# A change to a kernel

A Trainium2 kernel in Tile. Each change is traced through the code before it is run; then its result is given, and at the end why.

## The inputs

From the reference program:

~~~python
D_MODEL = 1024
BATCH = 1
SEQ = 2048
DEPTH = 1
DEC_BATCH = 1
DEC_SEQ = 32
PAST_LEN = 512
CHUNK = 64
HEAD_DIM = 64
A_HEADS = 4
A_WIDTH = A_HEADS * HEAD_DIM
CONV_W = 4
LRU_C = 8.0
B_HEADS = 4
B_WIDTH = B_HEADS * HEAD_DIM
C_HEADS = 8
C_KV_HEADS = 2
C_GROUP = C_HEADS // C_KV_HEADS
C_WIDTH = C_HEADS * HEAD_DIM
C_KV_WIDTH = C_KV_HEADS * HEAD_DIM
WINDOW = 128
D_MIX = A_WIDTH + B_WIDTH + C_WIDTH
IN_SIZES = (A_WIDTH, A_WIDTH, B_WIDTH, B_WIDTH, B_WIDTH, B_WIDTH, C_WIDTH, C_KV_WIDTH, C_KV_WIDTH)
D_IN = sum(IN_SIZES)
D_FF = -(-8 * D_MODEL // (3 * 256)) * 256
ALPHA = (2.0 * DEPTH) ** 0.25
BETA = (8.0 * DEPTH) ** -0.25
LN_EPS = 1e-5
NEG = -1e30
kernel_name = 'hybrid_stream_rglru_retention_swa_step'
_first_inputs = setup_inputs
_narrow_inputs = setup_inputs
~~~

The reference program's inputs, by name, type and shape:

~~~text
x_prompt: float32 [1, 2048, 1024]
x_sample: float32 [1, 32, 1024]
state_conv: float32 [1, 1, 3, 256]
state_lru: float32 [1, 1, 256]
state_ret: float32 [1, 1, 4, 64, 64]
cache_k: float32 [1, 1, 128, 2, 64]
cache_v: float32 [1, 1, 128, 2, 64]
ln_in_g: float32 [1024]
ln_in_b: float32 [1024]
w_in: float32 [1, 1024, 2304]
conv_w: float32 [1, 4, 256]
conv_b: float32 [1, 256]
w_rg_a: float32 [1, 4, 64, 64]
b_rg_a: float32 [1, 256]
w_rg_x: float32 [1, 4, 64, 64]
b_rg_x: float32 [1, 256]
lru_lambda: float32 [1, 256]
ret_gn_g: float32 [1, 256]
ret_gn_b: float32 [1, 256]
sinks: float32 [1, 8]
w_out: float32 [1, 1024, 1024]
ln1_g: float32 [1, 1024]
ln1_b: float32 [1, 1024]
w_gate: float32 [1, 1024, 2816]
w_up: float32 [1, 1024, 2816]
w_down: float32 [1, 2816, 1024]
ln2_g: float32 [1, 1024]
ln2_b: float32 [1, 1024]
~~~

## The kernel

This version passes the check below. Parts that the changes do not touch are left out, as marked.

~~~python
from contextlib import ExitStack
import numpy as np
import concourse.bass as bass
import concourse.tile as tile
from concourse import mybir
from concourse._compat import with_exitstack
F32 = mybir.dt.float32
F32R = mybir.dt.float32r
AF = mybir.ActivationFunctionType
ALU = mybir.AluOpType
AXL = mybir.AxisListType
D = 1024
SEQ = 2048
DEC = 32
HD = 64
KT = D // 128
D_IN = 2304
D_FF = 2816
FT = D_FF // 128
WINDOW = 128
WARM = 5
ALPHA = float(np.float32(2.0 ** 0.25))
EPS = 1e-5
GELU_C = 0.7978845608028654
BLOCKS = (256, 384, 384, 384, 384, 256)
NBLK = len(BLOCKS)
START = tuple(int(x) for x in np.cumsum((0,) + BLOCKS[:-1])) + (256, 1152)
GROUPS = ((0, 22),)
GROUPS0 = ((0, 4), (4, 8), (8, 12), (12, 16), (16, 18), (18, 22))
NUNIT, NSTAGE = 3, 3
FIRST_SHARE, SHARE, LAST_SHARE = 1.4, 1.35, 1.0
GROUPSS = (((0, 3), (3, 6), (6, 9), (9, 12), (12, 15), (15, 17), (17, 19), (19, 22)),) * 2
AFTER = (1, 1)
HALF = 448
PART = 2 * HALF
NPART = 2
NPAIR = 7
NRAW = 6
SM = {}
# ... lines 40 to 45 left out
SM_W = _at
TB = {}
# ... lines 48 to 52 left out
TB_W = _at
def tables():
    t = np.zeros((128, TB_W), np.float64)
    def put(name, a):
        t[:a.shape[0], TB[name][0]:TB[name][1]] = a.reshape(a.shape[0], -1)
# ... lines 58 to 77 left out
def tile_hybrid_step(ctx: ExitStack, tc: tile.TileContext, io, outs):
    nc = tc.nc
    pe, act, dve, pool, sp = nc.tensor, nc.scalar, nc.vector, nc.gpsimd, nc.sync
    cst = ctx.enter_context(tc.tile_pool(name="cst", bufs=1))
    tk = ctx.enter_context(tc.tile_pool(name="tk", bufs=1))
    dr = ctx.enter_context(tc.tile_pool(name="dr", bufs=1, space=bass.MemoryType.DRAM))
    ctx.enter_context(tc.manual_schedule())
    pm = ctx.enter_context(tc.tile_pool(name="pm", bufs=1, space=bass.MemoryType.PSUM))
    lefts, rights = ctx.enter_context(ExitStack()), ctx.enter_context(ExitStack())
    fw = rights.enter_context(tc.tile_pool(name="fw", bufs=1, side="right"))
    fas = rights.enter_context(ExitStack())
    fa = fas.enter_context(tc.tile_pool(name="fa", bufs=1, side="right"))
    mx = lefts.enter_context(tc.tile_pool(name="mx", bufs=1))
    sb = lefts.enter_context(tc.tile_pool(name="sb", bufs=1))
    ps = lefts.enter_context(tc.tile_pool(name="ps", bufs=1, space=bass.MemoryType.PSUM))
    def mmbank():
        return pm.tile([128, 512], F32, name="mm", bufs=4)
    def sdbank():
        return ps.tile([128, 512], F32, name="sd", bufs=4)
    def ptok(b):
        return BLOCKS[b] if b < NBLK else PART
    def ncol(b):
        return ptok(b) + (DEC if b == 0 else 0)
    def ttiles(b):
        t = [(i * 128, 128) for i in range(ptok(b) // 128)]
        return t + ([(ptok(b), DEC)] if b == 0 else [])
    tok, arrived = {}, {}
    side, express, pace = {}, {}, {"rate": 1.5, "credit": 0.0, "turn": [], "twice": False, "factor": 1.0, "turns": 0}
    def row_tile():
        return tk.tile([128, D], F32, name="tok", bufs=11)
    def load_x(b, ts=(0, 1, 2)):
        for t, (c0, rows) in enumerate(ttiles(b)):
            if t not in ts:
                continue
            x = row_tile()
            if c0 < BLOCKS[b]:
                sp.dma_start(x, io["x"][START[b] + c0:START[b] + c0 + 128, :])
            else:
                sp.dma_start(x[:DEC, :], io["xs"])
            tok.setdefault(b, []).append(x)
        arrived[b] = pace["turns"] + 5
    rows1 = {}
    cols0 = dr.tile([128, KT, 256 + DEC], F32, name="cols0")
    cols1 = {(s, th, kh): dr.tile([128, 4, HALF], F32, name=f"cols{s}{th}{kh}")
             for s in range(NPART) for th in range(2) for kh in range(2)}
    def rows_of(b, t):
        key = (0, t) if b == 0 else START[b] // 128 + t
        if key not in rows1:
            rows1[key] = dr.tile([128, D], F32, name="rows" + "_".join(map(str, np.atleast_1d(key))))
        return rows1[key]
    def load_rows(b, ts):
        for t, (c0, rows) in enumerate(ttiles(b)):
            if t in ts:
                x = row_tile()
                sp.dma_start(x[:rows, :], rows_of(b, t)[:rows, :])
                tok.setdefault(b, []).append(x)
                arrived[b] = pace["turns"] + 5
    load_x(0, (0,))
    head = mx.tile([128, 144], F32, name="head")
    ident = head[:, :128]
    g_in, b_in = head[:, 128:136], head[:, 136:144]
    tb = mx.tile([128, TB_W], F32, name="tb")
    sm = mx.tile([128, SM_W], F32, name="sm")
    sp.dma_start(head, io["head"])
    mhalf = cst.tile([128, 4], F32, name="mhalf")
    pool.memset(mhalf, -0.5)
    warm = cst.tile([128, 1], F32, name="warm")
# ... lines 145 to 150 left out
    def T(n):
        return tb[:, TB[n][0]:TB[n][1]]
    def S(n):
        return sm[:, SM[n][0]:SM[n][1]]
# ... lines 155 to 165 left out
    def raw(u):
        return plan[u][0] in "OD" and plan[u][1] == 0
    kept = {}
    def keeps(u):
        kind, b, x = plan[u][:3]
        return kind in "WO" and b == 1 + (x % 2 == 0)
    def known(u):
        kind, b, x = plan[u][:3]
        return kind in "WO" and b > 1 + (x % 2 == 0)
    def unit_pair(u):
        pair = fw.tile([128, 2048], F32R, name="pair", bufs=NUNIT)
        whi[u], wlo[u] = pair[:, 0:1024], pair[:, 1024:2048]
        return pair
    def feed(i):
        while front["dma"] < min(len(plan), i + 6):
# ... lines 181 to 186 left out
            else:
# ... lines 188 to 190 left out
                staged[u] = fw.tile([128, 1024], F32, name="stage", bufs=NSTAGE)
                sp.dma_start(staged[u], plan[u][3])
            front["dma"] += 1
    def first_part(u, tile_=None):
        unit_pair(u)
        act.activation(whi[u], staged[u], AF.Copy)
        front["hi"] = u + 1
    def second_part(u, eng=dve):
        eng.tensor_tensor(wlo[u], staged[u], whi[u].bitcast(F32), op=ALU.subtract)
        pace["credit"] -= 1.25
        front["lo"] = u + 1
        if keeps(u):
            key = plan[u][0], plan[u][2]
            kept[key] = dr.tile([128, 2048], F32, name="kept%s%d" % key)
            for c, w in ((0, whi[u]), (1024, wlo[u])):
                later(lambda c=c, w=w: sp.dma_start(kept[key][:, c:c + 1024], w.bitcast(F32)))
    def split(i):
        while front["hi"] < min(front["dma"], i + NUNIT):
            first_part(front["hi"])
        while front["lo"] < min(front["hi"], i + 2):
            second_part(front["lo"])
    norming = []
    def start(name, gen, fast=0):
        side[name] = gen
        if fast:
            express[name] = fast
        else:
            pace["turn"].append(name)
    def advance(name):
        try:
            c = next(side[name])
            return 0.5 if c is None else c
        except StopIteration:
            del side[name]
            if not express.pop(name, 0):
                pace["turn"].remove(name)
            return 0.0
    def step():
        for name, n in list(express.items()):
            for _ in range(n):
                if name in side:
                    advance(name)
        pace["turns"] += 1
        pace["credit"] = min(pace["credit"], 1.0) + pace["rate"]
        for name in pace["turn"][:]:
            if pace["credit"] <= 0.0:
                break
            pace["turn"].remove(name)
            pace["turn"].append(name)
            pace["credit"] -= advance(name)
    def wait(turns):
        until = pace["turns"] + turns
        while pace["turns"] < until:
            yield 0.0
    def pipeline(gens, every):
        gens, active, n = list(gens), [], 0
        while gens or active:
            if gens and n % every == 0:
                active.append(gens.pop(0))
            cost = 0.0
            for g in active[:]:
                try:
                    c = next(g)
                    cost += 0.5 if c is None else c
                except StopIteration:
                    active.remove(g)
            n += 1
            yield cost
    def drain(*names):
        while any(n in side for n in names):
            before = len(side), norming[:]
            pace["turns"] += 1
            for n in names:
                if n in side:
                    advance(n)
            if norming and norming[0] not in names and (len(side), norming[:]) == before:
                advance(norming[0])
    late = []
    def later(fn):
        late.append(fn)
    def run_late():
        fs = late[:]
        late.clear()
        for f in fs:
            f()
    def bcast(name):
        t = row_tile()
        src = io[name]
        sp.dma_start(t, bass.AP(tensor=src.tensor, offset=src.offset, ap=[[0, 128], [1, D]]))
        return t
    def norm(name, b, g, be):
        while norming or len(tok.get(b, ())) < len(ttiles(b)) or pace["turns"] < arrived.get(b, 0):
            yield 0.0
        norming.append(name)
        n = len(ttiles(b))
        gt, bt = bcast(g), bcast(be)
        here = pace["turns"] + 4
        st = sb.tile([128, n, 2, 6], F32, name="ln_st", bufs=2)
        mv = sb.tile([128, n, 2], F32, name="ln_mv", bufs=2)
        rs = sb.tile([128, n], F32, name="ln_rs", bufs=2)
        def tile_(t, rows):
            x = tok[b][t][:rows, :]
            for i in range(2):
                dve.bn_stats(st[:rows, t, i, :], x[:, i * 512:(i + 1) * 512])
            dve.bn_aggr(mv[:rows, t, :], st[:rows, t])
            dve.tensor_scalar(rs[:rows, t:t + 1], mv[:rows, t, 1:2], EPS, None, op0=ALU.add)
            yield 1.75
            pool.tensor_tensor(rs[:rows, t:t + 1], rs[:rows, t:t + 1], mhalf[:rows, 0:1], op=ALU.pow)
            yield 0.1
            while pace["turns"] < here:
                yield 0.0
            dve.scalar_tensor_tensor(x, x, mv[:rows, t, 0:1], gt[:rows, :], op0=ALU.subtract, op1=ALU.mult)
            yield 1.35
            dve.scalar_tensor_tensor(x, x, rs[:rows, t:t + 1], bt[:rows, :], op0=ALU.mult, op1=ALU.add)
            yield 1.35
        yield from pipeline([tile_(t, rows) for t, (_, rows) in enumerate(ttiles(b))], 1)
        norming.clear()
    def gained(b):
        while norming:
            yield 0.0
        norming.append("g0")
        gt, bt = bcast("ln_in_g"), bcast("ln_in_b")
        yield from wait(4)
        for op, w in ((ALU.mult, gt), (ALU.add, bt)):
            for t, (_, rows) in enumerate(ttiles(b)):
                x = tok[b][t][:rows, :]
                dve.tensor_tensor(x, x, w[:rows, :], op=op)
                yield 1.2
        norming.clear()
    def to_features(b, hi, lo):
        def half(t, c0, rows, h):
            p = (mmbank if b == 1 and t == 2 else sdbank)().rearrange("p (f c) -> p f c", f=4)
            for f in range(4):
                ft = 4 * h + f
                pe.transpose(p[:, f, :rows], tok[b][t][:rows, ft * 128:(ft + 1) * 128], ident[:rows, :rows])
            dst = (slice(None), slice(4 * h, 4 * h + 4), slice(c0, c0 + rows))
            act.activation(hi[dst], p[:, :, :rows], AF.Copy)
            yield 0.1
            dve.tensor_tensor(lo[dst], p[:, :, :rows], hi.bitcast(F32)[dst], op=ALU.subtract)
            yield 0.7
        yield from pipeline([half(t, c0, rows, h) for t, (c0, rows) in enumerate(ttiles(b)) for h in range(2)], 1)
    def hl(b, tag, k=8, bufs=1):
        n = ncol(b)
        at = {"hO": sb, "hA": fa}.get(tag, fw)
        return (at.tile([128, k, n], F32R, name=tag + "h", bufs=bufs),
                at.tile([128, k, n], F32R, name=tag + "l", bufs=bufs))
    def to_memory(b):
        def half(t, c0, rows, h):
# ... lines 339 to 342 left out
            stg = sb.tile([128, 4, 128], F32, name="stg", bufs=3)
# ... lines 344 to 353 left out
            yield 0.1
        yield from pipeline([half(t, c0, rows, h) for t, (c0, rows) in enumerate(ttiles(b)) for h in range(2)], 2)
    hA, hOab, hOc, hB = {}, {}, {}, {}
    def ln0(b):
        yield from norm(f"n{b}", b, "ln_in_g", "ln_in_b")
    def h0(b):
        hA[b] = hl(b, "hA")
        yield from to_features(b, *hA[b])
    def ln1(b):
        yield from norm(f"m{b}", b, "ln1_g", "ln1_b")
        for t, (_, rows) in enumerate(ttiles(b)):
            sp.dma_start(rows_of(b, t)[:rows, :], tok[b][t][:rows, :])
        yield from wait(2)
        yield from to_memory(b)
        del tok[b]
        if b + 3 < NBLK:
            load_x(b + 3)
    def columns0():
        h, l = hB[0] = hl(0, "hA")
        n = ncol(0)
        for k0, k1 in ((0, 3), (3, 6), (6, 8)):
            w = row_tile()[:, :(k1 - k0) * n].rearrange("p (k c) -> p k c", c=n)
            sp.dma_start(w, cols0[:, k0:k1, :])
            yield from wait(4)
            for k in range(k0, k1):
                act.activation(h[:, k, :], w[:, k - k0, :], AF.Copy)
                dve.tensor_tensor(l[:, k, :], w[:, k - k0, :], h[:, k, :].bitcast(F32), op=ALU.subtract)
                yield 0.5
    def ln2(b):
        after = max(b, NBLK - 1) + 1
        ahead = 11 - 2 - len(ttiles(b))
        mine = tok[b]
        gt, bt = bcast("ln2_g"), bcast("ln2_b")
        here = pace["turns"] + 5
        n = len(ttiles(b))
        st = sb.tile([128, n, 2, 6], F32, name="ln_st", bufs=2)
        mv = sb.tile([128, n, 2], F32, name="ln_mv", bufs=2)
        rs = sb.tile([128, n], F32, name="ln_rs", bufs=2)
        more = list(range(len(ttiles(after)))) if after < NBLK + NPART else []
        for _ in range(min(ahead, len(more))):
            load_rows(after, (more.pop(0),))
        def tile_(t, c0, rows):
            x = mine[t][:rows, :]
            for i in range(2):
                dve.bn_stats(st[:rows, t, i, :], x[:, i * 512:(i + 1) * 512])
            dve.bn_aggr(mv[:rows, t, :], st[:rows, t])
            dve.tensor_scalar(rs[:rows, t:t + 1], mv[:rows, t, 1:2], EPS, None, op0=ALU.add)
            yield 1.75
            pool.tensor_tensor(rs[:rows, t:t + 1], rs[:rows, t:t + 1], mhalf[:rows, 0:1], op=ALU.pow)
            yield 0.1
            while pace["turns"] < here:
                yield 0.0
            dve.scalar_tensor_tensor(x, x, mv[:rows, t, 0:1], gt[:rows, :], op0=ALU.subtract, op1=ALU.mult)
            yield 1.35
            dve.scalar_tensor_tensor(x, x, rs[:rows, t:t + 1], bt[:rows, :], op0=ALU.mult, op1=ALU.add)
            yield 1.35
            if c0 < ptok(b):
                sp.dma_start(outs["y"][START[b] + c0:START[b] + c0 + 128, :], x)
            else:
                sp.dma_start(outs["ys"], x)
            mine[t] = None
            if more:
                load_rows(after, (more.pop(0),))
            yield 0.0
        yield from pipeline([tile_(t, c0, rows) for t, (c0, rows) in enumerate(ttiles(b))], 2)
        del gt, bt
        while more:
            load_rows(after, (more.pop(0),))
        del tok[b]
    kb = mx.tile([128, 512], F32, name="kb")
    ks = S("ck")
    axtail = mx.tile([128, 2, 3], F32, name="axtail")
    lru = mx.tile([128, 2], F32, name="lru")
    ret = mx.tile([128, 2, 128], F32, name="ret")
    ret_s = S("ret").rearrange("p (t e) -> p t e", t=2)
    lam = mx.tile([128, 8, 2], F32, name="lam")
    hb = mx.tile([128, 2, 2], F32, name="hb")
    SBUFS = {}
    for kv in range(2):
        SBUFS["e", kv] = mx.tile([128, 2, 193], F32, name=f"sbe{kv}")
        SBUFS["o", kv] = mx.tile([128, 2, 257], F32, name=f"sbo{kv}")
# ... lines 435 to 439 left out
    def prepare(b):
# ... lines 441 to 443 left out
        dve.tensor_scalar(mx, ab, 0.0, None, op0=ALU.max)
        dve.tensor_tensor(ab, ab, l, op=ALU.min)
        yield 0.4
        act.activation(y, ab, AF.Exp)
# ... lines 448 to 467 left out
    def out_ab(b):
        if b not in hOab:
            hOab[b] = hl(b, "hO", 4)
        return hOab[b]
    def parts_o(b, k):
        h, l = (hOab if k < 4 else hOc)[b]
        return h[:, k % 4, :], l[:, k % 4, :], oraw[b][:, k, :] if b in oraw else None
    def mix_a(b):
        P, N = ptok(b), ncol(b)
        L = P if N == P else P + 3 + DEC
        ax, ag = za[b]
        segs = [(0, 0, P)] if N == P else [(0, 0, P), (P + 3, P, DEC)]
        U = sb.tile([128, 2, L], F32, name="a_u")
        A = sb.tile([128, 2, L], F32, name="a_a")
        Q = ax
        def gated(i):
# ... lines 484 to 497 left out
            X = sb.tile([128, L], F32, name="a_x", bufs=2)
# ... lines 499 to 509 left out
            X = sb.tile([128, N], F32, name="a_x", bufs=2)
# ... lines 511 to 540 left out
        yield from pipeline([gated(i) for i in range(2)], 1)
        act.activation(Q[:, :, :L], Q[:, :, :L], AF.Sqrt, scale=0.25)
        yield 0.1
        yield from pipeline([scanned(i) for i in range(2)], 1)
        if b == NBLK - 1:
            sp.dma_start(outs["p_lru"], lru)
        if N > P:
            lru_s = sb.tile([128, 2], F32, name="lru_s")
            pool.tensor_copy(lru_s, Q[:, :, L - 1])
            sp.dma_start(outs["s_lru"], lru_s)
    def mix_b(b):
        P, N = ptok(b), ncol(b)
        z = zb[b]
        bv, bk, bq, bg = (z[:, 2 * i:2 * i + 2, :] for i in range(4))
        for i in range(2):
            X = sb.tile([128, N], F32, name="b_s")
# ... lines 557 to 561 left out
        def chunk(c0, n, state, gi):
            cs = slice(c0, c0 + n)
            vt = sb.tile([128, 2, 128], F32, name="b_v")
            kw = sb.tile([128, 4, 64], F32, name="b_k")
            sm_ = sb.tile([128, 4, 128], F32, name="b_s")
            qw = sb.tile([128, 2, 128], F32, name="b_q")
# ... lines 568 to 602 left out
            st = sb.tile([128, 4, 6], F32, name="b_st")
            mv = sb.tile([128, 4, 2], F32, name="b_mv")
            rs = sb.tile([128, 4], F32, name="b_rs")
# ... lines 606 to 613 left out
            on = sb.tile([128, 4, 64], F32, name="b_o")
# ... lines 615 to 644 left out
    def mix_c(b):
        P, N = ptok(b), ncol(b)
# ... lines 647 to 650 left out
        vt = vtok[b] = sb.tile([128, 3, 128], F32, name="c_v", bufs=2)
# ... lines 652 to 656 left out
        if N > P:
            vs = sb.tile([32, 128], F32, name="c_vs")
# ... lines 659 to 662 left out
            kst = sb.tile([32, 128], F32, name="c_kst")
            act.activation(kst, pk[:DEC, :128], AF.Copy)
            sp.dma_start(outs["s_k"], kst)
        if b == NBLK - 1:
# ... lines 667 to 669 left out
            kt = sb.tile([128, 128], F32, name="c_kst")
# ... lines 671 to 673 left out
        def part(dst, src):
            act.activation(oh[dst], src, AF.Copy)
            yield 0.1
            dve.tensor_tensor(ol[dst], src, oh.bitcast(F32)[dst], op=ALU.subtract)
            yield 0.4
        def chunk(c):
# ... lines 680 to 685 left out
            mx = sb.tile([128, 2, 2], F32, name="c_mx", bufs=3)
            den = sb.tile([128, 2, 2], F32, name="c_den", bufs=3)
# ... lines 688 to 717 left out
            for kv, s in enumerate(bufs):
                pp = sdbank().rearrange("p (k q) -> p k q", k=2)
                pt = sb.tile([128, 2, 256], F32, name="c_pt", bufs=2)
# ... lines 721 to 738 left out
        def sample():
            s = SBUFS["e", 0]
            mx = sb.tile([128, 2, 2], F32, name="c_mx", bufs=3)
            den = sb.tile([128, 2, 2], F32, name="c_den", bufs=3)
# ... lines 743 to 760 left out
            pt = sb.tile([128, 2, 2, 128], F32, name="c_pt", bufs=2)
# ... lines 762 to 774 left out
        yield from pipeline([chunk(c) for c in range(P // 64)] + ([sample()] if N > P else []), 3)
        pool.tensor_copy(kb[:, 0:128], kb[:, P:P + 128])
        yield
    def product(p, wh, wl, xh, xl):
        for x, (w, a) in enumerate(((wh, xh), (wl, xh), (wh, xl))):
            if x == 1 and pace["twice"]:
                step()
            for k in range(8):
                pe.matmul(p, w[:, k, :], a[:, k, :], start=(x == 0 and k == 0), stop=(x == 2 and k == 7))
    def w_unit(b, f, wh, wl):
        P, N = ptok(b), ncol(b)
# ... lines 786 to 790 left out
        if f == 0:
            drain(f"C{b - 1}")
            zc[b] = (sb.tile([128, P // 64, 4, 64], F32, name="zq"),
                     sb.tile([128, 4, DEC], F32, name="zqs") if N > P else None,
                     sb.tile([128, N], F32, name="zv"))
        if f == 10:
            drain(f"B{b - 1}")
            zb[b] = sb.tile([128, 8, N], F32, name="zb")
        if f == 6:
            drain(f"A{b - 1}")
            L = P if N == P else P + 3 + DEC
            za[b] = (sb.tile([128, 2, L + 3], F32, name="zax"), sb.tile([128, 2, N], F32, name="zag"))
# ... lines 803 to 825 left out
    def gu_unit(b, f, s, wh, wl):
        N = ncol(b)
# ... lines 828 to 833 left out
        if s == 0:
            t = gate_bank[f] = fw.tile([128, N], F32, name="g_t", bufs=2)
            act.activation(t, p[:, :N], AF.Tanh, scale=0.5)
            dve.scalar_tensor_tensor(t, t, 1.0, p[:, :N], op0=ALU.add, op1=ALU.mult)
        else:
# ... lines 839 to 846 left out
            if N > ptok(b):
                gs = fw.tile([128, DEC], F32, name="g_s", bufs=6)
# ... lines 849 to 853 left out
        tiles = ttiles(b)
# ... lines 855 to 874 left out
    def accumulate(b, key, half, fresh, only=None):
        for t, (c0, rows) in enumerate(ttiles(b)):
# ... lines 877 to 896 left out
    def whole_o(b):
        P, N = ptok(b), ncol(b)
        oraw[b] = sb.tile([128, 8, DEC], F32, name="oraw")
        for k, (oh, ol) in ((0, hOab[b]), (4, hOc[b])):
            dve.tensor_tensor(oraw[b][:, k:k + 4, :], oh[:, :, P:N].bitcast(F32), ol[:, :, P:N].bitcast(F32),
                              op=ALU.add)
    seq = []
    def q_w(b, f0, f1):
        for f in range(f0, f1):
            seq.append(("W", b, f, io["win"][f]))
    def q_o(b):
        for i in range(8):
            seq.append(("O", b, i, io["wout"][i]))
    def q_d(b, g):
        f0, f1 = GROUPS0[g]
        for half in range(2):
            for x in range((f1 - f0) // 2):
                seq.append(("D", b, (g, half, x), io["wdn"][half * (FT // 2) + f0 // 2 + x]))
    def q_gu(b, a0, a1):
        for f in range(a0, a1):
            seq.append(("G", b, (f, 0), io["wgu"][2 * f]))
            seq.append(("G", b, (f, 1), io["wgu"][2 * f + 1]))
            if f == FT - 1:
                finish("x0")
                do(lambda: first_weights())
            for g, (f0, f1) in enumerate(GROUPS0):
                if f == f1 - 1:
                    q_d(b, g)
    def do(fn):
        seq.append(("do", fn))
    def begin(name, gen, b, fast=0):
        do(lambda: start(f"{name}{b}", gen(b), fast))
    def finish(*names):
        do(lambda: drain(*names))
    def share(x):
        do(lambda: pace.update(factor=x, twice=True))
    def unit_time(kind, b):
        if kind in "WG":
            return 0.024 * (ncol(b) / 2.4 + 14)
        return 1.4 * (ptok(b) // 128) + (0.4 if b == 0 else 0.0)
    def mixers(b):
        return f"A{b}", f"B{b}", f"C{b}"
    def first():
# ... lines 940 to 942 left out
        tiles, N = ttiles(0), ncol(0)
        st = sb.tile([128, 3, 2, 6], F32, name="ln_st", bufs=2)
        mv = sb.tile([128, 3, 2], F32, name="ln_mv", bufs=2)
        rs = sb.tile([128, 3], F32, name="ln_rs", bufs=2)
        banks_ = [mmbank() for _ in range(4)] + [sdbank() for _ in range(4)]
        def applied(t):
            c0, rows = tiles[t]
            x = tok[0][t][:rows, :]
            lo_, hi_ = (slice(0, 512), slice(512, 1024)) if t == 2 else (slice(0, 0), slice(0, 1024))
            dve.scalar_tensor_tensor(mv[:rows, t, 1:2], mv[:rows, t, 0:1], -1.0, rs[:rows, t:t + 1],
                                     op0=ALU.mult, op1=ALU.mult)
            act.activation(x[:, hi_], x[:, hi_], AF.Identity, bias=mv[:rows, t, 1:2], scale=rs[:rows, t:t + 1])
            if t == 2:
                dve.tensor_scalar(x[:, lo_], x[:, lo_], rs[:rows, t:t + 1], mv[:rows, t, 1:2],
                                  op0=ALU.mult, op1=ALU.add)
            for k in range(8):
                pe.transpose(banks_[k][:, c0:c0 + rows], x[:, k * 128:(k + 1) * 128], ident[:rows, :rows])
        for t, (_, rows) in enumerate(tiles):
# ... lines 961 to 973 left out
        whole = sb.tile([128, 8, N], F32, name="zb")
# ... lines 975 to 1035 left out
    def run():
        plan.extend(s for s in seq if s[0] != "do")
        i = 0
        for s in seq:
            if s[0] == "do":
                s[1]()
                continue
            kind, b, x, _ = s
            pace["rate"] = pace["factor"] * unit_time(kind, b) / 2
            feed(i)
            split(i)
            feed(i)
            split(i)
            run_late()
            step()
            wh, wl = whi.pop(i), wlo.pop(i)
            if kind == "W":
                w_unit(b, x, wh, wl)
            elif kind == "G":
                gu_unit(b, *x, wh, wl)
            elif kind == "O":
                half, kp = divmod(x, 4)
                t_unit(b, ("O", half), [parts_o(b, k) for k in (2 * kp, 2 * kp + 1)], wh, wl, staged.get(i),
                       kp == 0, kp == 3)
                if kp == 3:
                    accumulate(b, ("O", half), half, True)
            else:
                g, half, kp = x
                f0, f1 = GROUPS0[g]
                end = f0 + 2 * kp + 2 == f1
                t_unit(b, ("D", half), [G[k] for k in (f0 + 2 * kp, f0 + 2 * kp + 1)], wh, wl, staged.get(i),
                       kp == 0, end)
                if end:
                    accumulate(b, ("D", half), half, g == 0)
            staged.pop(i, None)
            i += 1
        run_late()
        assert not side and not late, (list(side), late)
    xp = pg = wp = None
    def change():
        nonlocal xp, pg
        lefts.close()
        xp = lefts.enter_context(tc.tile_pool(name="xp", bufs=1))
        pg = lefts.enter_context(tc.tile_pool(name="pg", bufs=1, space=bass.MemoryType.PSUM))
        start("x0", columns_first())
    def first_weights():
        nonlocal wp
        fas.close()
        wp = lefts.enter_context(tc.tile_pool(name="wp", bufs=1))
        loads()
        start("w0", (need([(0, 0, n)]) and None for n in ("b11", "t1", "t2")))
    def gbank(n=HALF):
        return pg.tile([128, 512], F32, name="gu", bufs=4)[:, :n]
    def two():
        return xp.tile([128, 2, HALF], F32, name="two", bufs=4)
    X, GT, whole_x = {}, {}, {}
    def factor(n):
        at, c = (xp, 4) if n in ("a11", "s1", "s2", "a12") else (sb, 3)
        X[n] = at.tile([128, 4, HALF], F32R, name="xl", bufs=c), at.tile([128, 4, HALF], F32R, name="xh", bufs=c)
    def columns_first():
# ... lines 1096 to 1098 left out
        b, c, d = (xp.tile([128, 4, HALF], F32, name="g", bufs=3) for _ in range(3))
        for x, th, kh in ((b, 1, 0), (c, 1, 1), (d, 0, 1)):
            yield from wait(4)
            sp.dma_start(x, cols1[0, th, kh])
        whole_x.update(a22=c, s3=b, s4=d)
        for n in ("a11", "s2", "s1", "a12"):
            factor(n)
        yield from wait(5)
        for i in range(2):
            k = slice(2 * i, 2 * i + 2)
            e = two()
            def split(n, w):
                act.activation(X[n][1][:, k, :], w, AF.Copy)
                yield 0.1
                dve.tensor_tensor(X[n][0][:, k, :], w, X[n][1][:, k, :].bitcast(F32), op=ALU.subtract)
                yield 1.1
            dve.tensor_tensor(b[:, k, :], a[i], b[:, k, :], op=ALU.subtract)
            yield from split("a11", a[i])
            dve.tensor_tensor(e, c[:, k, :], b[:, k, :], op=ALU.subtract)
            yield from split("a12", d[:, k, :])
# ... lines 1119 to 1122 left out
    def columns_rest():
        for n in ("a22", "s3", "s4"):
            factor(n)
            act.activation(X[n][1], whole_x[n], AF.Copy)
            yield
            dve.tensor_tensor(X[n][0], whole_x[n], X[n][1].bitcast(F32), op=ALU.subtract)
            yield
# ... lines 1130 to 1143 left out
            def hi(n, x):
                act.activation(X[n][1][:, k, :], w[x], AF.Copy)
            def lo(n, x):
                dve.tensor_tensor(X[n][0][:, k, :], w[x], X[n][1][:, k, :].bitcast(F32), op=ALU.subtract)
            def sums(x, a, b, op=ALU.subtract):
                dve.tensor_tensor(w[x], w[a], w[b], op=op)
# ... lines 1150 to 1176 left out
    def step_more(more):
        owed["more"] = min(owed["more"], 0.0) + 1.3
        while owed["more"] > 0.0:
            c = next(more, None)
            if c is None:
                break
            owed["more"] -= c
# ... lines 1184 to 1186 left out
    def w_load(key, src):
        def fn():
            whole_w[key] = wp.tile([128, 512], F32, name="ww", bufs=NRAW)
            landed[key] = clock["slot"] + 2
            clock["raw"] += 1
            sp.dma_start(whole_w[key], src)
        jobs.append(("load", fn, ()))
    kept_pair = {}
    def new_pair(key):
        at, n = (wp, 3) if clock["made"] % NPAIR < 3 else (sb, NPAIR - 3)
        clock["made"] += 1
        pair = at.tile([128, 2, 512], F32R, name="pair", bufs=n)
        pairs[key] = pair[:, 0, :], pair[:, 1, :]
        clock["pairs"] += 1
        if key[0] == 0 and key[2] in ("t1", "t2", "t3", "t4"):
            kept_pair[key] = pair
        return pair
    def w_hi(key, x):
        def fn():
            new_pair(key)
            act.activation(pairs[key][1], whole_w[x], AF.Copy)
        jobs.append(("pair", fn, (x,)))
    def w_lo(key, x, last=False):
        def fn():
            dve.tensor_tensor(pairs[key][0], whole_w[x], pairs[key][1].bitcast(F32), op=ALU.subtract)
            if last:
                free(x)
        ends[key] = len(jobs)
        jobs.append(("do", fn, (x,)))
    def w_sum(x, a, b, last=None):
        def fn():
            dve.tensor_tensor(whole_w[x], whole_w[a], whole_w[b], op=ALU.subtract)
            if last:
                free(last)
        jobs.append(("do", fn, (a, b)))
    sums = {}
    def w_keep(key):
        def fn():
            sums[key[1:]] = dr.tile([128, 2, 512], F32, name="sum%d%s" % key[1:])
            sp.dma_start(sums[key[1:]], kept_pair[key].bitcast(F32))
        jobs.append(("store", fn, ()))
    def w_known(key):
        def fn():
            sp.dma_start(new_pair(key).bitcast(F32), sums[key[1:]])
        ends[key] = len(jobs)
        jobs.append(("pair", fn, ()))
    def free(x):
        del whole_w[x]
        clock["raw"] -= 1
# ... lines 1236 to 1253 left out
        for x, half, kh in ((a, 0, 0), (b, 1, 0), (c, 1, 1), (d, 0, 1)):
# ... lines 1255 to 1278 left out
    def weights_d(s, g, half):
        f0, f1 = GROUPSS[s][g]
        for f in range(f0, f1 + 1):
            if f < f1:
                w_load((s, f, half), io["wdn"][half * (FT // 2) + f // 2][:, (f % 2) * 512:(f % 2) * 512 + 512])
            if f > f0:
                w_hi((s, f - 1, half), (s, f - 1, half))
                w_lo((s, f - 1, half), (s, f - 1, half), True)
    def loads():
        while clock["next"] < len(jobs) and (jobs[clock["next"]][0] != "load" or clock["raw"] < NRAW):
            kind, fn, _ = jobs[clock["next"]]
            if kind == "load":
                fn()
            clock["next"] += 1
    def job():
        kind, fn, _ = jobs[clock["done"]]
        if kind == "pair" and clock["pairs"] == NPAIR:
            return False
        if kind != "load":
            fn()
        clock["done"] += 1
        return True
    def background(n):
        clock["slot"] += 1
        loads()
        while n and clock["done"] < clock["next"]:
            kind, _, on = jobs[clock["done"]]
            if any(landed.get(k, 0) > clock["slot"] for k in on) or not job():
                break
            n -= kind not in ("load", "store")
    def need(keys):
        for k in keys:
            while clock["done"] <= ends[k]:
                loads()
                assert clock["done"] < clock["next"] and job(), k
        return [pairs[k] for k in keys]
    def drop(keys):
        for k in keys:
            del pairs[k]
            kept_pair.pop(k, None)
            clock["pairs"] -= 1
    def ending(s):
        n = len(GROUPSS[s])
        return range(n - AFTER[s], n)
    def due(s, f):
        return [g for g in range(len(GROUPSS[s]) - AFTER[s]) if GROUPSS[s][g][1] == f]
    ends = {}
    for s_ in range(NPART):
# ... lines 1327 to 1337 left out
    def behind(*fns):
        lag.append(fns)
    def catch_up():
        fs = lag[:]
        lag.clear()
        for fns in fs:
            for f in fns:
                f()
    def gu(s, f):
        bank, v = {}, {}
        def multiply(n, left, right, first):
            if first:
                bank[n] = gbank()
            (wl, wh), = need([(s, f, right)])
            xl, xh = X[left]
            for x, (w, a) in enumerate(((wh, xh), (wl, xh), (wh, xl))):
                for k in range(4):
                    pe.matmul(bank[n], w[:, k * 128:k * 128 + 128], a[:, k, :],
                              start=first and x == 0 and k == 0,
                              stop=x == 2 and k == 3, skip_group_check=not first)
            drop([(s, f, right)])
        def after_p1():
            x = two()
            v["t1"], v["g1"] = x[:, 0, :], x[:, 1, :]
            act.activation(v["t1"], bank["x"], AF.Copy)
        def after_p5():
            x = v["raw"] = two()
            v["u2"], v["p5"] = x[:, 0, :], x[:, 1, :]
            act.activation(v["p5"], bank["z"], AF.Copy)
        def after_p6():
            dve.tensor_tensor(v["u2"], v["t1"], bank["y"], op=ALU.add)
        def after_p2():
            act.activation(v["g1"], bank["x"], AF.Tanh, scale=0.5)
        def after_p4():
            dve.scalar_tensor_tensor(v["g1"], v["g1"], 1.0, bank["x"], op0=ALU.add, op1=ALU.mult)
        def after_p7():
            x = two()
            v["c"], v["g2"] = x[:, 0, :], x[:, 1, :]
            v["u3"] = v["t1"]
            dve.tensor_tensor(v["u3"], v["t1"], bank["y"], op=ALU.add)
            dve.tensor_tensor(v["c"], v["u3"], bank["v"], op=ALU.subtract)
            dve.tensor_tensor(v["p5"], v["u3"], v["p5"], op=ALU.add)
            act.activation(v["g2"], v["c"], AF.Tanh, scale=0.5)
        def after_p3():
            t = GT[f] = xp.tile([128, 2, PART], F32R, name="g", bufs=3)
            dve.tensor_tensor(v["u2"], v["u2"], bank["z"], op=ALU.add)
            dve.scalar_tensor_tensor(v["u2"], v["g1"], 0.5, v["u2"], op0=ALU.mult, op1=ALU.mult)
            dve.scalar_tensor_tensor(v["g2"], v["g2"], 1.0, v["c"], op0=ALU.add, op1=ALU.mult)
            act.activation(t[:, 1, :HALF], v["u2"], AF.Copy)
            dve.scalar_tensor_tensor(v["p5"], v["g2"], 0.5, v["p5"], op0=ALU.mult, op1=ALU.mult)
            act.activation(t[:, 1, HALF:], v["p5"], AF.Copy)
        def low():
            t = GT[f]
            dve.tensor_tensor(t[:, 0, :], v["raw"].rearrange("p a b -> p (a b)"), t[:, 1, :].bitcast(F32),
                              op=ALU.subtract)
        for n, left, right, first, then in (
                ("x", "a11", "b11", True, after_p1), ("z", "s1", "t1", True, after_p5),
                ("y", "s2", "t2", True, after_p6), ("x", "a12", "b21", False, after_p2),
                ("v", "a22", "t4", True, after_p4), ("y", "s3", "t3", False, after_p7),
                ("z", "s4", "b22", False, after_p3)):
            multiply(n, left, right, first)
            catch_up()
            behind(then)
            background(3)
            pace["rate"] = 1.3 if s else 0.6
            step()
            if left == "s2":
                for g in due(s, f):
                    down(s, g)
        behind(low)
    def d_part(s, half, t, fs, bank, first, last):
        for f in fs:
            wl, wh = pairs[s, f, half]
            gl, gh = (GT[f][:, i, t * 128:t * 128 + 128] for i in range(2))
            pe.matmul(bank, gh, wh, start=first and f == fs[0], stop=False)
            pe.matmul(bank, gl, wh, start=False, stop=False)
            pe.matmul(bank, gh, wl, start=False, stop=last and f == fs[-1])
    def d_add(s, half, t, bank, fresh):
        r = tok[NBLK + s][t][:, half * 512:half * 512 + 512]
        if fresh:
            dve.scalar_tensor_tensor(r, r, ALPHA, bank, op0=ALU.mult, op1=ALU.add)
        else:
            dve.tensor_tensor(r, r, bank, op=ALU.add)
    def down(s, g, more=None):
        fs = list(range(*GROUPSS[s][g]))
        catch_up()
        for half in range(2):
            need([(s, f, half) for f in fs])
            banks_ = {}
            if half == 0 and g in ending(s):
                for t in range(5):
                    banks_[t] = mmbank() if t < 4 else gbank(512)
                    d_part(s, half, t, fs[:-1], banks_[t], True, False)
            for t in range(PART // 128):
                if t in banks_:
                    d_part(s, half, t, fs[-1:], banks_[t], False, True)
                else:
                    banks_[t] = mmbank()
                    d_part(s, half, t, fs, banks_[t], True, True)
                name = "y0" if s == 0 else f"y{NBLK + s - 1}"
                while name in side and (half or len(tok.get(NBLK + s, ())) <= t):
                    pace["turns"] += 1
                    advance(name)
                catch_up()
                behind(lambda t=t, b=banks_[t], half=half: d_add(s, half, t, b, g == 0))
                if more:
                    step_more(more)
                background(3)
                pace["rate"] = 1.2
                step()
            drop([(s, f, half) for f in fs])
    def finale(s, g):
        b = NBLK + s
        fs = list(range(*GROUPSS[s][g]))
        need([(s, f, half) for half in range(2) for f in fs])
# ... lines 1453 to 1455 left out
        st = sb.tile([128, n, 4, 6], F32, name="end_st")
        mv = sb.tile([128, n, 2], F32, name="end_mv")
        rs = sb.tile([128, n], F32, name="end_rs")
        def products(t, half, c, bank, fs=fs):
            for f in fs:
                wl, wh = (w[:, c] for w in pairs[s, f, half])
                gl, gh = (GT[f][:, i, t * 128:t * 128 + 128] for i in range(2))
                o = bank[:, :c.stop - c.start]
                pe.matmul(o, gh, wh, start=f == first, stop=False)
                pe.matmul(o, gl, wh, start=False, stop=False)
                pe.matmul(o, gh, wl, start=False, stop=f == last)
        def stats(t, half, c, bank):
            c0, w = half * 512 + c.start, c.stop - c.start
            r = tok[b][t][:, c0:c0 + w]
            dve.tensor_tensor(r, r, bank[:, :w], op=ALU.add)
            for k in range(w // 256):
                dve.bn_stats(st[:, t, c0 // 256 + k, :], r[:, k * 256:k * 256 + 256])
        def scales(t):
            dve.bn_aggr(mv[:, t, :], st[:, t])
            dve.tensor_scalar(rs[:, t:t + 1], mv[:, t, 1:2], EPS, None, op0=ALU.add)
            pool.tensor_tensor(rs[:, t:t + 1], rs[:, t:t + 1], mhalf[:, 0:1], op=ALU.pow)
        def centre(t):
            dve.scalar_tensor_tensor(mv[:, t, 1:2], mv[:, t, 0:1], -1.0, rs[:, t:t + 1],
                                     op0=ALU.mult, op1=ALU.mult)
        def normal(t, c):
            x = tok[b][t][:, c]
            act.activation(x, x, AF.Identity, bias=mv[:, t, 1:2], scale=rs[:, t:t + 1])
        def store(t, c):
            sp.dma_start(outs["y"][START[b] + t * 128:START[b] + t * 128 + 128, c], tok[b][t][:, c])
        def affine(t, c, e0, e1):
            x = tok[b][t][:, c]
            e0.tensor_tensor(x, x, gt[:, c], op=ALU.mult)
            e1.tensor_tensor(x, x, bt[:, c], op=ALU.add)
            store(t, c)
        def whole(t, c):
            x = tok[b][t][:, c]
            dve.scalar_tensor_tensor(x, x, mv[:, t, 0:1], gt[:, c], op0=ALU.subtract, op1=ALU.mult)
            dve.scalar_tensor_tensor(x, x, rs[:, t:t + 1], bt[:, c], op0=ALU.mult, op1=ALU.add)
            store(t, c)
        every = slice(0, 512)
        early = {}
        for t, half in ((0, 0), (0, 1), (1, 0), (1, 1), (2, 0)):
            early[t, half] = mmbank() if len(early) < 4 else gbank(512)
            products(t, half, every, early[t, half], fs[:-1])
        def rest(t, half):
            bank = early.pop((t, half), None)
            if bank is not None:
                products(t, half, every, bank, fs[-1:])
            else:
                bank = mmbank()
                products(t, half, every, bank)
            return bank
        for t in range(n - 1):
            bank = rest(t, 0)
            if t:
                centre(t - 1)
                normal(t - 1, slice(0, 1024))
            stats(t, 0, every, bank)
            if t:
                affine(t - 1, slice(0, 512), dve, pool)
            bank = rest(t, 1)
            stats(t, 1, every, bank)
            scales(t)
            if t:
                affine(t - 1, slice(512, 1024), dve, pool)
        t = n - 1
        bank = mmbank()
        products(t, 0, every, bank)
        centre(t - 1)
        normal(t - 1, slice(0, 1024))
        stats(t, 0, every, bank)
        affine(t - 1, slice(0, 512), dve, pool)
        for c in (slice(0, 256), slice(256, 512)):
            bank = mmbank()
            products(t, 1, c, bank)
            stats(t, 1, c, bank)
        scales(t)
        affine(t - 1, slice(512, 1024), dve, pool)
        centre(t)
        c0, c1, c2 = slice(0, 384), slice(384, 768), slice(768, 1024)
        normal(t, c2)
        whole(t, c0)
        affine(t, c2, pool, pool)
        whole(t, c1)
    run()
    rights.close()
    sb = rights.enter_context(tc.tile_pool(name="sb2", bufs=1, side="right"))
    pace.update(rate=1.9, credit=0.0, twice=False)
    start("x1", columns_rest(), 2)
    for s_ in range(NPART):
        for f_ in range(FT):
            gu(s_, f_)
            if (s_, f_) == (0, 0):
                start("y0", ln2(0))
        if s_ < NPART - 1:
# ... lines 1551 to 1554 left out
            for _ in more_:
                pass
            start(f"y{NBLK + s_}", ln2(NBLK + s_))
        else:
            finale(s_, *ending(s_))
    assert not side and not late, (list(side), late)
def kernel(**inputs):
    import concourse.bacc as _bacc
    from concourse.bass_utils import run_bass_kernel_spmd as _run
    x = {k: np.asarray(v) for k, v in inputs.items()}
    f = np.float32
    def tiles(a):
        return np.moveaxis(a.reshape(a.shape[:-1] + (2, 128)), -1, 0)
    smalls = np.zeros((128, SM_W), f)
    def put(name, a):
        smalls[:a.shape[0], SM[name][0]:SM[name][1]] = a.reshape(a.shape[0], -1)
# ... lines 1571 to 1603 left out
    rows = [np.arange(512)]
    for t in range(4):
        rows += [512 + t * 64 + np.arange(64), 512 + 256 + t * 64 + np.arange(64)]
    rows = np.concatenate(rows)
# ... lines 1608 to 1627 left out
    for n, a in ins.items():
        a = np.ascontiguousarray(a)
        arrays[f"in_{n}"] = a
        io[n] = nc.dram_tensor(f"in_{n}", a.shape, mybir.dt.from_np(a.dtype), kind="ExternalInput").ap()
    for n, s in shapes.items():
        outs[n] = nc.dram_tensor(f"out_{n}", s, F32, kind="ExternalOutput").ap()
# ... lines 1634 to 1637 left out
    def conv(a):
        return np.ascontiguousarray(a.transpose(2, 1, 0)).reshape(1, 1, 3, 256)
    def lru(a):
        return np.ascontiguousarray(a.T).reshape(1, 1, 256)
    def state(a):
        return np.ascontiguousarray(a.transpose(1, 0, 2)).reshape(1, 1, 4, 64, 64)
# ... lines 1644 to 1649 left out
~~~

## The check

Each version is built for the chip and then run in the instruction-level simulator with its race detector on. The run must end, and the outputs must be finite and agree with the reference within bounds. A version can fail by a data race, a semaphore race, a deadlock, NaN or inf, wrong values, a read of memory that it has not written, or a refusal by the build. The simulator fills memory that was never written with NaN and refuses most reads of bytes that still belong to an earlier tile. Tile gives a tile its slot at its first write; tiles of one tag take their slots in the order in which the code first writes them, while other ready work may be reordered; a deadlock over slots is found when the kernel is built. The race detector takes semaphore waits and drains, with what follows from them, as order. Queue order serves between TensorE's matmuls and transposes, except in the row-tile case below; on another engine it does not order a compute instruction's write after an earlier compute instruction's read, whatever the distance. It also counts as data races, when nothing orders them, two engines on one PSUM bank and 32-partition quadrant, reads included; two matmuls from different row tiles of one tiling mode into one bank and quadrant; and two Pool instructions in which different Q7 cores both read or both write the same 16 partitions, the cores being counted from each operand's start partition. A wait on an engine's compute instruction covers its earlier compute instructions. Most reads of SBUF or PSUM bytes last written under another tensor's name are refused, padding included.

## Change 1, to the kernel above

~~~diff
--- before.py
+++ after.py
@@ -102,7 +102,7 @@
         t = [(i * 128, 128) for i in range(ptok(b) // 128)]
         return t + ([(ptok(b), DEC)] if b == 0 else [])
     tok, arrived = {}, {}
-    side, express, pace = {}, {}, {"rate": 1.5, "credit": 0.0, "turn": [], "twice": False, "factor": 1.0, "turns": 0}
+    side, express, pace = {}, {}, {"rate": 1.5, "credit": 0.0, "turn": [], "twice": False, "factor": 1.0, "turns": 0, "most": 1.0}
     def row_tile():
         return tk.tile([128, D], F32, name="tok", bufs=11)
     def load_x(b, ts=(0, 1, 2)):
@@ -231,7 +231,7 @@
                 if name in side:
                     advance(name)
         pace["turns"] += 1
-        pace["credit"] = min(pace["credit"], 1.0) + pace["rate"]
+        pace["credit"] = min(pace["credit"], pace["most"]) + pace["rate"]
         for name in pace["turn"][:]:
             if pace["credit"] <= 0.0:
                 break
@@ -242,7 +242,7 @@
         until = pace["turns"] + turns
         while pace["turns"] < until:
             yield 0.0
-    def pipeline(gens, every):
+    def pipeline(gens, every, apart=False):
         gens, active, n = list(gens), [], 0
         while gens or active:
             if gens and n % every == 0:
@@ -252,11 +252,23 @@
                 try:
                     c = next(g)
                     cost += 0.5 if c is None else c
+                    if apart and cost:
+                        yield cost
+                        cost = 0.0
                 except StopIteration:
                     active.remove(g)
             n += 1
-            yield cost
+            if cost or not apart:
+                yield cost
     def drain(*names):
+        live=[n for n in names if n in side]
+        tot=[0.0,0]
+        _adv=advance
+        def adv(n):
+            c=_adv(n); tot[0]+=c; tot[1]+=1; return c
+        _drain(adv,*names)
+        if live: print("drain",names,"cost %.1f stages %d"%tuple(tot),"live",live)
+    def _drain(advance,*names):
         while any(n in side for n in names):
             before = len(side), norming[:]
             pace["turns"] += 1
@@ -381,7 +393,7 @@
                 yield 0.5
     def ln2(b):
         after = max(b, NBLK - 1) + 1
-        ahead = 11 - 2 - len(ttiles(b))
+        ahead = 11 - (2 if b else 0) - len(ttiles(b))
         mine = tok[b]
         gt, bt = bcast("ln2_g"), bcast("ln2_b")
         here = pace["turns"] + 5
@@ -394,11 +406,12 @@
             load_rows(after, (more.pop(0),))
         def tile_(t, c0, rows):
             x = mine[t][:rows, :]
-            for i in range(2):
-                dve.bn_stats(st[:rows, t, i, :], x[:, i * 512:(i + 1) * 512])
+            dve.bn_stats(st[:rows, t, 0, :], x[:, 0:512])
+            yield 0.7
+            dve.bn_stats(st[:rows, t, 1, :], x[:, 512:1024])
             dve.bn_aggr(mv[:rows, t, :], st[:rows, t])
             dve.tensor_scalar(rs[:rows, t:t + 1], mv[:rows, t, 1:2], EPS, None, op0=ALU.add)
-            yield 1.75
+            yield 1.05
             pool.tensor_tensor(rs[:rows, t:t + 1], rs[:rows, t:t + 1], mhalf[:rows, 0:1], op=ALU.pow)
             yield 0.1
             while pace["turns"] < here:
@@ -415,7 +428,7 @@
             if more:
                 load_rows(after, (more.pop(0),))
             yield 0.0
-        yield from pipeline([tile_(t, c0, rows) for t, (c0, rows) in enumerate(ttiles(b))], 2)
+        yield from pipeline([tile_(t, c0, rows) for t, (c0, rows) in enumerate(ttiles(b))], 2, True)
         del gt, bt
         while more:
             load_rows(after, (more.pop(0),))
@@ -1084,8 +1097,12 @@
         wp = lefts.enter_context(tc.tile_pool(name="wp", bufs=1))
         loads()
         start("w0", (need([(0, 0, n)]) and None for n in ("b11", "t1", "t2")))
-    def gbank(n=HALF):
-        return pg.tile([128, 512], F32, name="gu", bufs=4)[:, :n]
+    gbanks = {"x": 0, "z": 1, "y": 2, "v": 3}
+    def gbank(role, n=HALF):
+        return pg.tile([128, 512], F32, name="gu%d" % gbanks[role])[:, :n]
+    def turn_banks():
+        x, z, y, v = (gbanks[r] for r in "xzyv")
+        gbanks.update(x=x, z=y, y=v, v=z)
     def two():
         return xp.tile([128, 2, HALF], F32, name="two", bufs=4)
     X, GT, whole_x = {}, {}, {}
@@ -1347,7 +1364,7 @@
         bank, v = {}, {}
         def multiply(n, left, right, first):
             if first:
-                bank[n] = gbank()
+                bank[n] = gbank(n)
             (wl, wh), = need([(s, f, right)])
             xl, xh = X[left]
             for x, (w, a) in enumerate(((wh, xh), (wl, xh), (wh, xl))):
@@ -1404,6 +1421,7 @@
             if left == "s2":
                 for g in due(s, f):
                     down(s, g)
+        turn_banks()
         behind(low)
     def d_part(s, half, t, fs, bank, first, last):
         for f in fs:
@@ -1426,7 +1444,7 @@
             banks_ = {}
             if half == 0 and g in ending(s):
                 for t in range(5):
-                    banks_[t] = mmbank() if t < 4 else gbank(512)
+                    banks_[t] = mmbank() if t < 4 else gbank("x", 512)
                     d_part(s, half, t, fs[:-1], banks_[t], True, False)
             for t in range(PART // 128):
                 if t in banks_:
@@ -1435,7 +1453,7 @@
                     banks_[t] = mmbank()
                     d_part(s, half, t, fs, banks_[t], True, True)
                 name = "y0" if s == 0 else f"y{NBLK + s - 1}"
-                while name in side and (half or len(tok.get(NBLK + s, ())) <= t):
+                while name in side and len(tok.get(NBLK + s, ())) <= t:
                     pace["turns"] += 1
                     advance(name)
                 catch_up()
@@ -1495,7 +1513,7 @@
         every = slice(0, 512)
         early = {}
         for t, half in ((0, 0), (0, 1), (1, 0), (1, 1), (2, 0)):
-            early[t, half] = mmbank() if len(early) < 4 else gbank(512)
+            early[t, half] = mmbank() if len(early) < 4 else gbank("x", 512)
             products(t, half, every, early[t, half], fs[:-1])
         def rest(t, half):
             bank = early.pop((t, half), None)
@@ -1540,7 +1558,7 @@
     run()
     rights.close()
     sb = rights.enter_context(tc.tile_pool(name="sb2", bufs=1, side="right"))
-    pace.update(rate=1.9, credit=0.0, twice=False)
+    pace.update(rate=1.9, credit=0.0, twice=False, most=0.0)
     start("x1", columns_rest(), 2)
     for s_ in range(NPART):
         for f_ in range(FT):
~~~

### Trace

1. The diff, hunk by hunk.
   - `pace` gains `"most": 1.0`. `step` caps credit at `pace["most"]`, and the last hunk sets it to 0.0 after `run()`. These are Python numbers only.
   - `pipeline` gains `apart`: it yields per generator stage, and skips a yield whose cost is zero.
   - `drain` is wrapped to count and print; the old body becomes `_drain(advance, *names)`.
   - `ln2`: `ahead` becomes `11 - (2 if b else 0) - len(ttiles(b))`. This touches tag `tok` (11 slots in pool `tk`).
   - `ln2.tile_`: the two `bn_stats` are separated by a yield, and its pipeline is called with `True`.
   - `gbank`: one tag `gu` with 4 buffers becomes four tags `gu0`..`gu3` with one buffer each. `turn_banks` permutes the roles after each `gu`.
   - `multiply`, `down` and `finale` pass a role to `gbank`.
   - `down`: the `half or` in its advance loop goes.

2. The credit cap. With `most` = 0.0, each step starts from at most 0 plus the rate. Since `rate` is 0.6, 1.2 or 1.3, credit becomes positive again after a few steps, so side generators still advance. Only the interleaving moves.

3. Can `pipeline(..., True)` spin without yielding? `tile_` yields 0.0 while `pace["turns"] < here`, and a round of zeros now produces no outer yield, so turns could not advance. By hand for b = 0, three tiles, every = 2:
   - n=0 gives 0.7; n=1 gives 1.05; n=2 gives 0.1 and 0.7.
   - n=3 gives 0 and 1.05; n=4 gives 0, 0.1 and 0.7 unless tile 0 is already past its wait.
   - `step` advances a name in `pace["turn"]`, such as `y0`, at most once per turn, and `down` adds a turn before each advance, so each outer yield costs at least one turn.
   - With `here` = T0 + 5, the sixth outer resumption sees turns at T0 + 5 or more. Before that the resumptions end at 0.7, 1.05, 0.1, 0.7 and 1.05, all nonzero. An all-zero round cannot occur first.
   With seven tiles the opening is the same. No endless loop.

4. `drain`. `_adv=advance` is the outer function, and `_drain` receives `adv` in its place. `advance` returns 0.0 on the end of a generator, so the sum works. `norming` and `side` are still the outer ones. The print reaches no instruction.

5. PSUM roles. Four tags with one bank each still take 4 banks, beside 4 of `mm`: 8 in total. `turn_banks` maps x→0, z→2, y→3, v→1 after the first unit, a permutation. Reuse by the next unit:
   - x in bank 0: the last reader is `after_p4`, traced by `catch_up` after the second y product, so before the next unit.
   - z takes old y, last read in `after_p7`, traced after the last z product.
   - y takes old v, also last read in `after_p7`.
   - v takes old z, read by `after_p3`, traced after the next unit's first x product and well before its v product.
   Every old reader precedes the new first write in the code. Each tile owns its bank, so the collision rule the Trainium skill gives per bank and quadrant is met by the tile dependencies.

6. `gbank("x", 512)` in `down` and `finale`. It is reached only for g in `ending(s)`, after the last `gu`, when x has been read out. In `down`, its `d_add` is traced within the same half, before `gu(1,0)` asks for x. Legal and ordered.

7. The `bn_stats` split. Both halves of `st` are still written before `bn_aggr` on the same tile, and Tile adds the waits. Nothing is read unwritten.

8. `down` without `half or`. The first half advances `ln2` until `tok[NBLK + s]` has more than t tiles, and the second half finds all seven listed. For s = 1, `ln2(6)` has `ahead` = 11 - 2 - 7 = 2, and the other five rows are loaded after the stores of tiles 0 to 4. Its rest runs in later steps. Closed for the row list.

9. `ahead` for b = 0. `ttiles(0)` has 256/128 = 2 tiles plus the 32-row one: 3. So `ahead` = 11 - 0 - 3 = 8; it was 6. `after` = max(0, 5) + 1 = 6, and `ttiles(6)` has 896/128 = 7. The loop runs min(8, 7) = 7 times, where it ran 6.
   Are there slots? Live in tag `tok`: three tiles in `mine`, then `gt` and `bt` from `bcast`, both through `row_tile()`, then seven rows: 3 + 2 + 7 = 12 against `bufs=11`. Before: 3 + 2 + 6 = 11, exactly full, with the seventh loaded only after `mine[t] = None`.

10. Can any of the eleven be released before the seventh load? All precede the `yield from pipeline(...)` in the code.
    - `mine[t]`: still to be normalised, and stored by `sp.dma_start(outs["y"]...)`, traced after that load on the same SP queue.
    - `gt`, `bt`: read by `scalar_tensor_tensor` for every tile, the last at t = 2, after the load.
    - The six earlier rows: read by `d_add` in `down(0, 0)` and by `ln2(6)`, later still.
    Nothing traced before the load frees a slot.

11. Could later work free one while the load waits? The kernel runs under `tc.manual_schedule()`, which points to the written order being kept per engine. Then SP sits at the seventh load.
    - Release of `mine[0]` needs an SP store behind it: a cycle.
    - Release of `gt` needs DVE through the third tile, which at rate 0.6 and one advance per step is spread over several `gu` units. DVE's evacuations between need products whose weights `w_load` puts on SP behind the blocked load. `NRAW` = 6 and `NPAIR` = 7 bound what was fetched ahead, so this also tends to close a cycle.
    If SP's ready store may pass the waiting load, the cycle opens and only delay remains; the printed lines do not settle how far the manual schedule allows that.

12. Weighing. The banks, pipeline, drain and pacing close. The one fault is the twelfth `tok` tile in eleven slots, waiting on releases traced after it, partly on its own queue. The forecast is a slot deadlock found while building, with the remaining doubt being reordering of the stores before the load.

Verdict before the run: it deadlocks (chance of passing: 30 in 100).

### Result

The version deadlocked.

~~~text
DeadlockException: Deadlock detected!
Tile tok_10762 (needed by I-10763, InstDMACopy from kernel.py::132) is waiting for a slot of tag 'tok' (without tag= or offset=, a tile's tag is its name) of pool 'tk' (bufs=11); all of that tag's slots are held by tok_10743, tok_10745, tok_10750, tok_10752, tok_10754, tok_10756, tok_10758, tok_10760, tok_8124, tok_8126, tok_8128.
Tile gu0_10902 (needed by I-10903, InstMatmult from kernel.py::1372) is waiting for a slot of tag 'gu0' (without tag= or offset=, a tile's tag is its name) of pool 'pg' (bufs=1); all of that tag's slots are held by gu0_10716.
If the tiles on a line above must be live at the same time, raise bufs= for their tag or give some of them another tag.
  line 1652, in kernel: with tile.TileContext(nc) as tc:
~~~

## Trying a fix

Steps 9 and 10 found this: tok_10762 is the seventh row, refused by the eleven named holders, three of mine, gt, bt and six rows. gu0_10902 waits in its wake. The repair restores the two slots in ahead; a twelfth buffer would need space not shown.

~~~diff
--- before.py
+++ after.py
@@ -394,5 +394,5 @@
     def ln2(b):
         after = max(b, NBLK - 1) + 1
-        ahead = 11 - (2 if b else 0) - len(ttiles(b))
+        ahead = 11 - 2 - len(ttiles(b))
         mine = tok[b]
         gt, bt = bcast("ln2_g"), bcast("ln2_b")
~~~

For b = 0, ahead is 6, so 3 + 2 + 6 fills the eleven slots exactly, and the seventh row is loaded after the store of tile 0, traced before it. For b = 6 it stays 2. The bank roles hand over only after traced readers. The remaining risk is ln2 running on past down, now that the second half no longer exhausts it, or a clash in left-out lines; both look small. Chance of passing: 87 in 100.

The patched version passed the check.

The run confirms that with six rows fetched ahead the patched version builds and passes the check; it was not run on a chip. That gu0_10902 waited only in the wake of the row load is an inference, though that line is gone too. The patch cures the fault and gives up one part of the change, the early load of the seventh row for `b` = 0. The other hunks stay, none proven alone.

## Why change 1 failed

The rule that decides the case: a tile keeps its slot until its last access, so a load beyond `bufs` needs a release that can come before it. It follows from the code and from the build's refusal. The starting kernel was protected by the 2 in `ahead = 11 - 2 - len(ttiles(b))`, which stands for `gt` and `bt`, since both come from `row_tile()`.

On a chip. The build stops while the instructions are being ordered, so no program exists and nothing reaches a chip.

The trace in hindsight. The forecast was right. Steps 9 and 10 decided it, and both hold: the slot count, and the absence of any release traced before the load.

Step 11 rested partly on a guess about how far `tc.manual_schedule()` keeps the written order, and left open whether a store could pass the waiting load. The result shows that no reordering freed a slot here. The exact cycle through `gu0` is only likely, since the message names no reader.

Steps 3 to 8 closed the pipeline, the drain wrapper and the bank roles. The patched version keeps all of these and passes, so none of them needed a repair for this check.

To carry over. When a change raises how many tiles of one tag are live at once, by fetching ahead or otherwise, count every live holder of that tag, broadcast rows included, against `bufs`. Then check that some release can come before the first write over that number: either its accesses are traced earlier, or they are traced later but can go ahead without waiting for that write.
